# A change to a kernel

A Trainium2 kernel in raw Bass. Each change is traced through the code before it is run; then its result is given, and at the end why.

## The inputs

From the reference program:

~~~python
D_MODEL = 1024
BATCH = 1
SEQ = 256
DEPTH = 2
CHUNK = 64
N_META = 16
SB_HEADS = 8
SB_HEAD_DIM = 64
SB_WIDTH = SB_HEADS * SB_HEAD_DIM
CONV_CH = D_MODEL // 2
CONV_K = 31
D_FF = 2816
Q_BLOCK = 128
NORM_EPS = 1e-6
LN_EPS = 1e-5
IN_SIZES = [SB_WIDTH, SB_WIDTH, SB_WIDTH, CONV_CH, CONV_CH, D_MODEL, D_MODEL]
IN_SPLITS = [int(s) for s in np.cumsum(IN_SIZES)[:-1]]
IN_WIDTH = int(sum(IN_SIZES))
N_MIXERS = 4
RMS_EPS = 1e-6
D_FF_2 = ((8 * D_MODEL // 3 + 255) // 256) * 256
DA_HEAD_DIM = 64
DA_HEADS = D_MODEL // (2 * DA_HEAD_DIM)
DA_QBLOCK = 128
RT_HEADS = 4
RT_KEY_DIM = D_MODEL // RT_HEADS
RT_VAL_DIM = 2 * RT_KEY_DIM
RT_CHUNK = 128
SG_WIDTH = 3 * D_MODEL
SG_GROUPS = 8
SG_CHUNK = 128
LRU_WIDTH = ((4 * D_MODEL // 3 + 255) // 256) * 256
LRU_BLOCK = 128
LRU_BLOCKS = LRU_WIDTH // LRU_BLOCK
CONV_WIDTH = 4
RG_C = 8.0
_drawn_inputs = setup_inputs
def setup_inputs(seed=0):
    out = dict(first_inputs(seed))
    for name, value in second_inputs(seed + 1).items():
        if name != "x":
            out[name + "_2"] = value
    return out
def setup_inputs(seed=0):
    import zlib
    import numpy as np
    out = dict(_drawn_inputs(seed))
    spreads = {}
    factors = {'ffn1_norm_2': 3.791,
     'ffn2_norm_2': 5.923,
     'da_q_gain_2': 4.668,
     'da_k_gain_2': 5.247,
     'da_subln_2': 10.688,
     'rt_subln_2': 58.0}
    for name, (base, spread) in spreads.items():
        noise = np.random.default_rng([zlib.crc32(name.encode()), seed]).standard_normal(out[name].shape)
        drawn = base * np.exp(spread * noise) if base else spread * noise
        out[name] = __import__('jax').numpy.asarray(drawn.astype(out[name].dtype))
    for name, factor in factors.items():
        out[name] = (out[name] * factor).astype(out[name].dtype)
    return out
~~~

## The kernel

This version passes the check below. Parts that the changes do not touch are left out, as marked.

~~~python
import math
from contextlib import ExitStack
import numpy as np
import concourse.bass as bass
from concourse import mybir
D = 1024
KD = D // 128
META = 16
SEQ = 256
T = META + SEQ
FF = 2816
FT = FF // 128
# ... lines 13 to 15 left out
RING = 4
CONV_K = 31
CH = 4
SB_HEADS = 8
DA_HEADS = 8
RT_HEADS = 4
# ... lines 22 to 24 left out
PHASES = ["ffn", "mix", "ffn", "ffn", "mix", "ffn", "final", "ffn", "da", "ffn", "ffn", "rt", "ffn"]
FINAL = PHASES.index("final")
# ... lines 27 to 35 left out
def bases():
    out, p, p8, p11, a, f = [], 0, 0, 0, 0, 0
    for kind in PHASES:
        out.append(dict(P=p, P8=p8, P11=p11, A=a, F=f))
        for count, cols in STREAM[kind]:
# ... lines 41 to 43 left out
            else:
                p11 += count
# ... lines 46 to 49 left out
COLS = [c for kind in PHASES for count, c in STREAM[kind] for _ in range(count)]
LN_EXP, SILU = "natural_log_exp_and_others", "silu_and_others"
def first_col(y):
    return 0 if y <= LAST_MIX else META
def u_base(y):
    return KD * (y if y <= FINAL else y - 1)
S_TILES = [(0, 0, T), (128, T, T - 128), (256, T + T - 128, T - 256)]
SW = S_TILES[2][1] + S_TILES[2][2]
PLACE = [*range(12, 20), *range(4, 12), *range(0, 4), *range(28, 36), *range(20, 28)]
A_SLOT, B_SLOT, V_SLOT, Q_SLOT, K_SLOT, G_SLOT = 12, 16, 0, 4, 8, 20
# ... lines 60 to 65 stand in the diff
    n = sum(GATES_AT[:half])
    return range(20 + n, 20 + n + GATES_AT[half]) if half < len(GATES_AT) else range(0)
def build(nc, w8, w11, xT, small, cst, lam, outT):
# ... lines 69 to 74 left out
    with ctx:
# ... lines 76 to 83 left out
        u_hi = sb("u_hi", [128, KD, T], f32r)
# ... lines 85 to 91 left out
        mean_d, mean_512, mean_128, mean_64, ident, ones_f, tri_f = (consts[:, i, :] for i in range(7))
        ones_r = sb("ones_r", [128, 128], f32r)
        tri_r = sb("tri_r", [128, 128], f32r)
# ... lines 95 to 98 left out
        lam2 = sb("lam2", [128, 5])
# ... lines 100 to 104 left out
        def rt_gain(j):
            return sgain[:, C0 + 3 + j:C0 + 4 + j]
# ... lines 107 to 143 left out
            dp = sb("dp", [128, 2, 384], f32, area)
            dst = sb("dst", [128, 16], f32, area)
            dt1 = sb("dt1", [128, 384], f32, area)
            da_ = sb("da_", [128, 384], f32, area)
# ... lines 148 to 163 left out
            rdec = sb("rdec", [128, 384], f32, area)
            rat = sb("rat", [128, 384], f32, area)
            rat_hi = sb("rat_hi", [128, 384], f32r, area)
            rat_lo = sb("rat_lo", [128, 384], f32r, area)
            ro = sb("ro", [128, 16, SEQ], f32, area)
            rosq = sb("rosq", [128, 4, SEQ], f32, area)
            rro = sb("rro", [128, SEQ], f32, area)
# ... lines 171 to 175 left out
        bank = [ctx.enter_context(nc.psum_tensor(f"bank{i}", [128, 512], f32)) for i in range(8)]
        NORM = bank[7]
        raw_loaded = [sem(f"raw_loaded{i}") for i in range(RING)]
        hi_ready, lo_ready, panel_used = sem("hi_ready"), sem("lo_ready"), sem("panel_used")
        a_evac = sem("a_evac")
        h_done, u_hi_ready, u_ready = sem("h_done"), sem("u_hi_ready"), sem("u_ready")
# ... lines 182 to 185 left out
        gain_loaded, const_loaded, const_r = (sem(s) for s in ("gain_loaded", "const_loaded", "const_r"))
# ... lines 187 to 209 left out
        d_nmax, d_exps, d_rec, d_c1, d_t1, d_a_done = (
            sem(s) for s in ("d_nmax", "d_exps", "d_rec", "d_c1", "d_t1", "d_a_done"))
# ... lines 212 to 215 left out
        r_vt_full, r_v_hi, r_v_ready, r_qk_hi, r_qk_ready, r_s_full = (
            sem(s) for s in ("r_vt_full", "r_v_hi", "r_v_ready", "r_qk_hi", "r_qk_ready", "r_s_full"))
        r_dec, r_at_done, r_at_hi, r_at_ready, r_av_full, r_o_done = (
            sem(s) for s in ("r_dec", "r_at_done", "r_at_hi", "r_at_ready", "r_av_full", "r_o_done"))
        r_osq, r_osum, r_ro_done, r_on_done = (sem(s) for s in ("r_osq", "r_osum", "r_ro_done", "r_on_done"))
# ... lines 221 to 226 left out
        def products(pe, out, slot, k, x_hi, x_lo, first, last):
            w_h, w_l = whi[:, slot, k * 128:k * 128 + 128], wlo[:, slot, k * 128:k * 128 + 128]
            pe.matmul(out, w_h, x_hi, start=first, stop=False)
            pe.matmul(out, w_h, x_lo, start=False, stop=False)
            return pe.matmul(out, w_l, x_hi, start=False, stop=last)
        def act_split(act, n, it=0):
            if not isinstance(it, int) or n < PANELS:
                act.wait_ge(raw_loaded[n % RING], 16 * (n // RING + 1) + 16 * it)
                if n >= RING:
                    act.wait_ge(panel_used, n - RING + 1 + RING * it)
                act.activation(whi[:, n % RING, 0:COLS[n]], raw[:, n % RING, 0:COLS[n]],
                               ACT.Copy).then_inc(hi_ready, 1)
        def dve_split(dve, n, it=0):
            if not isinstance(it, int) or n < PANELS:
                dve.wait_ge(hi_ready, n + 1 + RING * it)
                dve.tensor_tensor(wlo[:, n % RING, 0:COLS[n]], raw[:, n % RING, 0:COLS[n]],
                                  whi[:, n % RING, 0:COLS[n]], ALU.subtract).then_inc(lo_ready, 1)
        def act_update(act, y, f):
            if y == FINAL or y == len(PHASES):
                return
            act.wait_ge(h_done, KD * y + f + 1)
            act.activation(u_hi[:, f, win(y)], h[:, f, win(y)], ACT.Copy,
                           scale=gain[:, y, f:f + 1]).then_inc(u_hi_ready, 1)
        def dve_update(dve, y, f):
# ... lines 251 to 253 left out
            dve.scalar_tensor_tensor(out=u_lo[:, f, win(y)], in0=h[:, f, win(y)],
                                     scalar=gain[:, y, f:f + 1], in1=u_hi[:, f, win(y)],
                                     op0=ALU.mult, op1=ALU.subtract).then_inc(u_ready, 1)
        def pool_update(pool, y):
            for f in range(KD):
                pool.wait_ge(h_done, KD * y + f + 1)
                if f == 0:
                    if y > 0:
                        pool.wait_ge(norm_full, y)
                    pool.tensor_tensor(ssq[:, win(y)], h[:, f, win(y)], h[:, f, win(y)],
                                       ALU.mult).then_inc(ssq_done, 1)
                else:
                    pool.wait_ge(ssq_done, KD * y + f)
                    pool.tensor_tensor(sq[:, win(y)], h[:, f, win(y)], h[:, f, win(y)],
                                       ALU.mult).then_inc(sq_done, 1)
                    pool.wait_ge(sq_done, (KD - 1) * y + f)
                    pool.tensor_tensor(ssq[:, win(y)], ssq[:, win(y)], sq[:, win(y)],
# ... lines 271 to 276 stand in the diff
            pe.wait_ge(ssq_done, KD * (y + 1))
            pe.matmul(NORM[:, 0:width(y)], mean_d, ssq[:, win(y)],
                      start=True, stop=True).then_inc(norm_full, 1)
        def act_norm(act, y):
            act.preload_act_table_set(LN_EXP)
            act.wait_ge(norm_full, y + 1)
            act_rsqrt(act, R[:, win(y)], NORM[:, 0:width(y)], rms_eps, log_done, y + 1, R_ready)
        def act_rsqrt(act, out, src, eps, log_done, count, done):
            act.activation(out, src, ACT.Ln, bias=eps).then_inc(log_done, 1)
            act.wait_ge(log_done, count)
# ... lines 287 to 290 left out
        def _(sp):
            def load_x(i):
                half = KD // 2
                sp.dma_start(proj[:, half * i:half * i + half, :],
# ... lines 295 to 300 stand in the diff
                        n = n0 + j
                        if not empty:
# ... lines 303 to 310 stand in the diff
                with sp.Fori(first, count // RING) as it:
                    group(it)
            for y, kind in enumerate(PHASES):
                b = BASE[y]
                n, d8 = b["P"], b["P8"]
                for count, cols in STREAM[kind]:
                    if cols == K8:
                        panels(n, count, w8, d8, cols)
                        d8 += count
                    else:
                        panels(n, count, w11, b["P11"], cols)
                    n += count
            for f in range(KD):
                sp.wait_ge(h_done, KD * len(PHASES) + f + 1)
                sp.dma_start(outT[f * 128:f * 128 + 128, :], h[:, f, META:T]).then_inc(stored, 16)
            sp.wait_ge(stored, 16 * KD)
        @block.tensor
# ... lines 328 to 333 stand in the diff
                        pe.wait_ge(lo_ready, n + 1 + RING * it)
# ... lines 335 to 355 stand in the diff
                        pe.wait_ge(h_done, KD * (y + 1) + j - 1 + group * it)
                        for q in range(per_tile):
                            n = n0 + per_tile * j + q
# ... lines 359 to 366 stand in the diff
            def mix(y, l):
                b = BASE[y]
                P, A = b["P"], b["A"]
                W2, N2 = win(y + 1), width(y + 1)
                flat = qk[:, :, :].rearrange("p a t -> p (a t)")
                def in_panel(j, it=0, cols=T):
                    pe.wait_ge(lo_ready, P + j + 1 + RING * it)
                    pe.wait_ge(a_evac, A + j - 3 + RING * it)
                    for k in range(KD):
                        if j == 0 and isinstance(it, int) and k in (0, KD - 2, KD - 1):
                            pe.wait_ge(u_ready, u_base(y) + (KD - 2 if k == 0 else k + 1))
                        mm = products(pe, bank[(A + j) % 4][:, 0:cols], (P + j) % RING, k, u_hi[:, k, T - cols:T],
                                      u_lo[:, k, T - cols:T], k == 0, k == KD - 1)
                    mm.then_inc(panel_used, 1)
                def scores(hd):
# ... lines 382 to 388 left out
                    for i, (s0, c0, w) in enumerate(S_TILES):
                        for n, (kt, qt) in enumerate(((0, 8), (0, 12), (4, 8))):
                            ks, qs = (kt + f) * T + s0, (qt + f) * T + s0
                            mm = pe.matmul(bank[6 + hd % 2][:, c0:c0 + w], flat[rows, ks:ks + 128],
                                           flat[rows, qs:qs + w], start=(i == 0 and n == 0),
# ... lines 394 to 399 stand in the diff
                        for f in range(4):
                            at = (V_SLOT + f) * T + s0
                            mm = pe.transpose(bank[bk][:, f * 128:f * 128 + 128], vf[:, at:at + 128], ident)
                        mm.then_inc(vt_full, 1)
# ... lines 404 to 409 stand in the diff
                    for n, lk in enumerate((lk_hi, lk_lo)):
                        for i, (s0, c0, w) in enumerate(S_TILES):
                            for i2, (s2, c2, w2) in enumerate(S_TILES[i:]):
                                at = c0 + s2 - s0
                                mm = pe.matmul(bank[4][:, at:at + w2], (ones_r if i2 else tri_r)[:, :],
                                               lk[:, c2:c2 + w2], start=(n == 0 and i == 0 and i2 == 0),
                                               stop=(n == 1), skip_group_check=True)
                    mm.then_inc(c_full, 1)
                def weighted_values(hd):
# ... lines 419 to 424 left out
                    for i, (s0, c0, w) in enumerate(S_TILES):
                        for n, (vv, at) in enumerate(((v_hi, at_hi), (v_hi, at_lo), (v_lo, at_hi))):
                            mm = pe.matmul(bank[5][:, s0:T], vv[:, i, cols], at[:, hd % 2, c0:c0 + w],
# ... lines 428 to 434 stand in the diff
                    in_panel(j)
                with pe.Fori(1, 5) as it:
                    for j in range(RING):
                        in_panel(j, it)
                for t in range(SB_HEADS + 2):
                    if t < SB_HEADS:
                        scores(t)
                    if t == SB_HEADS + 1:
                        pe.wait_ge(ysq_done, CH * (l + 1))
                        for c in range(CH):
                            mm = pe.matmul(bank[6][:, 0:N2], mean_512, cpad[:, c, CPAD:CPAD + N2],
                                           start=(c == 0), stop=(c == CH - 1))
                        mm.then_inc(var_full, 1)
# ... lines 448 to 461 left out
                for part in range(2):
                    for p in range(4):
# ... lines 464 to 470 left out
                        for ff in range(2):
                            g = A + 36 + 8 * part + 2 * p + ff
                            pe.wait_ge(a_evac, g - 3)
                            for k in range(4):
                                x_hi, x_lo = ((qk[:, k, W2], qk[:, KD + k, W2]),
                                              (ao_hi[:, k, W2], ao_lo[:, k, W2]))[part]
                                mm = products(pe, bank[g % 4][:, 0:N2], n % RING, 4 * ff + k, x_hi,
                                              x_lo, k == 0, k == 3)
                        mm.then_inc(panel_used, 1)
                out_proj(y, P + 44, 1, KD, lambda k: (qk[:, k, W2], qk[:, KD + k, W2]), m_ready,
                         KD * (l + 1), N2)
# ... lines 482 to 492 stand in the diff
                b = BASE[y]
                def out_tiles(f0, f1, k0, k1):
                    if k0 == 0:
                        pe.wait_ge(a_evac, b["A"] + 24)
                    pe.wait_ge(d_y_ready, k1)
                    for f in range(f0, f1):
# ... lines 499 to 501 left out
                        for k in range(k0, k1):
                            first = f % 2 == 0 and k == 0
                            w_h, w_l = (w[:, n % RING, k * 128:k * 128 + 128] for w in (whi, wlo))
                            for i, (w, x) in enumerate(((w_h, dy_hi), (w_h, dy_lo), (w_l, dy_hi))):
                                mm = pe.matmul(bank[f // 2][:, SEQ * (f % 2):SEQ * (f % 2) + SEQ], w, x[:, k, :],
# ... lines 507 to 510 left out
                for t in range(DA_HEADS + 3):
# ... lines 512 to 515 left out
                    if t >= 3:
# ... lines 517 to 520 left out
                        for i, (c0, t0) in enumerate(((0, 0), (256, 128))):
                            for n, (vv, aa) in enumerate(((dv_hi, dT_hi), (dv_hi, dT_lo), (dv_lo, dT_hi))):
                                mm = pe.matmul(bank[3][:, t0:SEQ], vv[:, hd % 2, 128 * i:128 * i + 128],
# ... lines 524 to 526 left out
                    if 1 <= t <= DA_HEADS:
                        pe.wait_ge(a_evac, b["A"] + 3 * t)
                        for i in range(2):
                            mm = pe.transpose(bank[2][:, 128 * i:128 * i + 128],
# ... lines 531 to 579 left out
            def rt(y):
                b = BASE[y]
                for t in range(RT_HEADS + 2):
                    for c in range(8):
# ... lines 584 to 589 left out
                        if c == 0:
# ... lines 591 to 593 left out
                            for i in range(2):
                                for f in range(4):
                                    mm = pe.transpose(bank[2 + i][:, f * 128:f * 128 + 128],
# ... lines 597 to 602 left out
                            for i, (s0, c0, w) in enumerate(((0, 0, 256), (128, 256, 128))):
                                for f in range(2):
                                    for n, (kk, qq) in enumerate(((rqk_hi, rqk_hi), (rqk_hi, rqk_lo), (rqk_lo, rqk_hi))):
                                        mm = pe.matmul(bank[6][:, c0:c0 + w], kk[:, p, 2 + f, s0:s0 + 128],
# ... lines 607 to 610 left out
                        if c == 4:
# ... lines 612 to 615 left out
                            for f in range(4):
                                for i, (c0, t0) in enumerate(((0, 0), (256, 128))):
                                    for n, (vv, aa) in enumerate(((rv_hi, rat_hi), (rv_hi, rat_lo), (rv_lo, rat_hi))):
                                        at = 256 * (f % 2) + t0
                                        mm = pe.matmul(bank[4 + f // 2][:, at:at + SEQ - t0],
                                                       vv[:, i, f * 128:f * 128 + 128], aa[:, c0:c0 + SEQ - t0],
                                                       start=(f % 2 == 0 and i == 0 and n == 0),
                                                       stop=(i == 1 and n == 2), skip_group_check=True)
                            mm.then_inc(r_av_full, 1)
                        if c == 7:
# ... lines 626 to 628 left out
                            for f in range(4):
                                mm = pe.matmul(bank[7][:, 0:SEQ], mean_512, rosq[:, f, :], start=(f == 0),
# ... lines 631 to 637 stand in the diff
                    ffn(y)
                elif kind == "mix":
# ... lines 640 to 647 left out
        @block.scalar
        def _(act):
# ... lines 650 to 661 stand in the diff
            def out_proj(y, n0, per_tile):
                for f in range(KD):
                    if per_tile == 1 and f < KD - 1:
                        act_split(act, n0 + f + RING)
                        act_update(act, y + 1, f)
                        continue
                    act_update(act, y + 1, f)
                    for q in range(per_tile):
                        act_split(act, n0 + per_tile * f + q + RING)
            def ffn(y):
                b, W = BASE[y], win(y)
                act_norm(act, y)
                def pair(it):
                    for p in range(2):
                        f, g, F = 2 * it + p, b["A"] + 2 * p, b["F"] + p
# ... lines 677 to 695 left out
            def mix(y, l):
                b = BASE[y]
                P, A, H = b["P"], b["A"], SB_HEADS * l
# ... lines 699 to 803 left out
            def da(y):
                b = BASE[y]
                P, A = b["P"], b["A"]
# ... lines 807 to 847 left out
            def rt(y):
                b = BASE[y]
                P, A = b["P"], b["A"]
# ... lines 851 to 854 left out
                for t in range(RT_HEADS + 2):
                    for c in range(8):
# ... lines 857 to 860 left out
                        if 1 <= t <= RT_HEADS and c == 0:
# ... lines 862 to 866 left out
                            act.activation(rdec[:, :], rdist[:, :], ACT.Exp,
                                           scale=math.log(1.0 - 2.0 ** (-5 - hd))).then_inc(r_dec, 1)
                        if t >= RT_HEADS:
                            act.wait_ge(a_evac, A + 8 * t + c + 1)
                            act.activation(rsg[:, c % 2, :], rg[:, c % 2, :], ACT.Silu).then_inc(r_silu, 1)
                        act_split(act, P + 8 * t + c + RING)
                        if j >= 1:
                            gated_hi(j - 1)
                        if t < RT_HEADS and c == 3:
                            act.wait_ge(a_evac, A + 8 * t + 4)
                            act.activation(rqk_hi[:, t % 2, :, :], rqk[:, t % 2, :, :], ACT.Copy).then_inc(r_qk_hi, 1)
                        if not 1 <= t <= RT_HEADS:
                            continue
                        hd = t - 1
                        if c == 0:
# ... lines 882 to 888 stand in the diff
                            act.wait_ge(r_o_done, 2 * (hd + 1))
                            act.activation(rosq[:, :, :], ro[:, 4 * hd:4 * hd + 4, :], ACT.Square).then_inc(r_osq, 1)
                gated_hi(15)
                out_proj(y, P + 48, 2)
            layer = 0
            for y, kind in enumerate(PHASES):
# ... lines 895 to 899 left out
                elif kind == "final":
                    act_norm(act, y)
                    act.wait_ge(lam_step, 2)
                    act.activation(lam2[:, 0:2], lam2[:, 0:2], ACT.Exp).then_inc(lam_exp, 1)
                    for f in range(KD):
                        act_update(act, y + 1, f)
# ... lines 906 to 910 left out
        def _(dve):
# ... lines 912 to 915 left out
            for i in range(2):
                dve.wait_ge(x_loaded[i], 16)
                for f in range(half * i, half * i + half):
# ... lines 919 to 931 stand in the diff
                    src = sources[f] if sources else bank[4 + f % 2][:, 0:N]
                    dve.wait_ge(panel_used, n0 + (f // 2 * 2 + 2 if sources and f < RING else per_tile * (f + 1)))
                    dve.scalar_tensor_tensor(out=h[:, f, W], in0=src, scalar=factor,
                                             in1=h[:, f, W], op0=ALU.mult, op1=ALU.add).then_inc(h_done, 1)
                    if per_tile == 1 and f > 0:
                        dve_update(dve, y + 1, f - 1)
                    if f == KD - 1:
                        dve_update(dve, y + 1, f)
                    for q in range(per_tile):
                        dve_split(dve, n0 + per_tile * f + q + RING)
                        if per_tile == 2 and q == 0 and f < KD - 1:
                            dve_update(dve, y + 1, f)
            def ffn(y):
                b, N, W = BASE[y], width(y), win(y)
                def tile(n, g, F, f, p, it, last):
# ... lines 947 to 962 left out
                        tile(b["P"] + 2 * p, b["A"] + 2 * p, b["F"] + p, 2 * it + p, p, it, False)
                for p in range(2):
                    f = FT - 2 + p
                    tile(b["P"] + 2 * f, b["A"] + 2 * f, b["F"] + f, f, p, 0, True)
                out_proj(y, b["P"] + 2 * FT, 2, 0.5, N)
            def mix(y, l):
                b = BASE[y]
                P, A, H = b["P"], b["A"], SB_HEADS * l
# ... lines 971 to 973 left out
                def read_out(j):
                    dve.wait_ge(panel_used, P + j + 1)
                    cols = T if j < 20 else N2
                    src, dst = bank[(A + j) % 4][:, 0:cols], proj[:, PLACE[j], T - cols:T]
                    if 8 <= j < 12:
                        dve.scalar_tensor_tensor(out=dst, in0=src, scalar=64 ** -0.5, in1=R[:, :],
                                                 op0=ALU.mult, op1=ALU.mult).then_inc(a_evac, 1)
                    else:
                        dve.tensor_tensor(dst, src, R[:, T - cols:T], ALU.mult).then_inc(a_evac, 1)
                    dve_split(dve, P + j + RING)
                def taps(count):
                    total, f0 = len(DVE_CONV) * CONV_K, T - N2
                    for i in range(state["tap"], min(state["tap"] + count, total)):
                        c, k = DVE_CONV[i % len(DVE_CONV)], i // len(DVE_CONV)
                        if k == 0:
                            dve.wait_ge(cin_done, CH * l + c + 1)
                            dve.tensor_scalar(cacc[:, c, W2], cpad[:, c, f0:T], conv_w(l, c, 0),
                                              conv_w(l, c, CONV_K), ALU.mult, ALU.add).then_inc(tap_done, 1)
                        else:
                            dve.wait_ge(tap_done, total * l + i - len(DVE_CONV) + 1)
                            dve.scalar_tensor_tensor(out=cacc[:, c, W2], in0=cpad[:, c, f0 + k:k + T],
# ... lines 995 to 1000 stand in the diff
                    if 5 <= j < 9:
                        c = j - 5
                        dve.wait_ge(b_gate, CH * l + c + 1)
                        dve.wait_ge(pad_done, l + 1)
                        dve.tensor_tensor(cpad[:, c, CPAD:CPAD + T], proj[:, B_SLOT + c, :],
                                          proj[:, A_SLOT + c, :], ALU.mult).then_inc(cin_done, 1)
# ... lines 1007 to 1097 left out
                out_proj(y, P + 44, 1, 1.0, N2)
            def da(y):
                b = BASE[y]
                P, A, W = b["P"], b["A"], win(y)
                slopes = [2.0 ** (-8.0 * (i + 1) / DA_HEADS) for i in range(DA_HEADS)]
                dve.wait_ge(lam_step, 5)
                dve.wait_ge(R_ready, y + 1)
                def read_out(j, dst):
                    dve.wait_ge(panel_used, P + j + 1)
                    dve.tensor_tensor(dst, bank[j % 2][:, 0:SEQ], R[:, W], ALU.mult).then_inc(a_evac, 1)
                    dve_split(dve, P + j + RING)
# ... lines 1109 to 1114 stand in the diff
                    if 1 <= t <= DA_HEADS:
                        hd = t - 1
                        dve.wait_ge(d_v_hi, hd + 1)
# ... lines 1118 to 1120 left out
                        for i, g in enumerate((q_gain, k_gain)):
                            dve.scalar_tensor_tensor(out=dn[:, i, :], in0=dqk[:, hd % 2, i, :], scalar=g,
                                                     in1=drq[:, i, :], op0=ALU.mult,
                                                     op1=ALU.mult).then_inc(d_n_done, 1)
                    if t < DA_HEADS:
                        read_out(3 * t + 1, dqk[:, t % 2, 1, :])
# ... lines 1127 to 1148 stand in the diff
                        dve.wait_ge(d_ro_done, t - 2)
                        dve.scalar_tensor_tensor(out=don[:, :], in0=do_[:, :], scalar=sub_gain, in1=dro[:, :],
                                                 op0=ALU.mult, op1=ALU.mult).then_inc(d_on_done, 1)
                    if 2 <= t <= DA_HEADS + 1:
# ... lines 1153 to 1155 left out
                    if 1 <= t <= DA_HEADS:
# ... lines 1157 to 1160 left out
                        for m in range(2):
                            dve.scalar_tensor_tensor(out=dsc[:, m, :], in0=dist[:, :], scalar=-slopes[hd],
                                                     in1=bank[6 + m][:, 0:384], op0=ALU.mult,
                                                     op1=ALU.add).then_inc(d_sc_done, 1)
                        dve.wait_ge(d_sc_done, 2 * (hd + 1))
                        dve.tensor_reduce(dst[:, 0:2], dsc[:, :, 0:128], AX.X, ALU.max).then_inc(d_max_done, 1)
                        dve.tensor_reduce(dst[:, 2:4], dsc[:, :, 128:384], AX.X, ALU.max).then_inc(d_max_done, 1)
                        dve.wait_ge(d_max_done, 2 * (hd + 1))
                        dve.tensor_scalar(dst[:, 4:8], dst[:, 0:4], -1.0, None, ALU.mult).then_inc(d_nmax, 1)
# ... lines 1170 to 1173 left out
                out_proj(y, P + 24, 1, 1.0, SEQ,
                         [bank[f // 2][:, SEQ * (f % 2):SEQ * (f % 2) + SEQ] if f < RING
                          else bank[4 + f % 2][:, 0:SEQ] for f in range(KD)])
            def rt(y):
# ... lines 1178 to 1183 stand in the diff
                    dve.tensor_tensor(rp[:, j % 2, :], ro[:, j, :], rsg[:, j % 2, :], ALU.mult).then_inc(r_p_done, 1)
                def gated_lo(j):
                    dve.wait_ge(r_y_hi, j + 1)
                    dve.tensor_tensor(ry_lo[:, j, :], rp[:, j % 2, :], ry_hi[:, j, :], ALU.subtract).then_inc(r_y_ready, 1)
# ... lines 1188 to 1194 stand in the diff
                        elif c >= 4:
                            dve.tensor_tensor(rv[:, c - 4, :], src, R[:, W], ALU.mult).then_inc(a_evac, 1)
                        else:
                            dve.scalar_tensor_tensor(out=rqk[:, t % 2, c, :], in0=src,
                                                     scalar=1.0 if c < 2 else 256 ** -0.5, in1=R[:, W],
                                                     op0=ALU.mult, op1=ALU.mult).then_inc(a_evac, 1)
                        if j >= 1:
                            gated(j - 1)
                        dve_split(dve, P + 8 * t + c + RING)
                        if j >= 1:
                            gated_lo(j - 1)
                        if t < RT_HEADS and c == 4:
                            dve.wait_ge(r_qk_hi, t + 1)
                            dve.tensor_tensor(rqk_lo[:, t % 2, :, :], rqk[:, t % 2, :, :], rqk_hi[:, t % 2, :, :],
                                              ALU.subtract).then_inc(r_qk_ready, 1)
# ... lines 1210 to 1231 stand in the diff
                            dve.wait_ge(r_av_full, hd + 1)
                            for i in range(2):
                                at = 4 * hd + 2 * i
                                dve.tensor_copy(ro[:, at:at + 2, :].rearrange("p a t -> p (a t)"),
# ... lines 1236 to 1238 left out
                out_proj(y, P + 48, 2, 1.0, SEQ)
            layer = 0
            for y, kind in enumerate(PHASES):
# ... lines 1242 to 1246 left out
                elif kind == "final":
# ... lines 1248 to 1251 left out
                    dve.tensor_scalar(sub_gain, sub_raw, 1.0 - LAM_INIT, None, ALU.mult).then_inc(lam_step, 1)
                    dve.tensor_scalar(q_gain, q_raw, 64 ** -0.5, None, ALU.mult).then_inc(lam_step, 1)
                    dve.wait_ge(R_ready, y + 1)
                    for f in range(KD):
                        dve.scalar_tensor_tensor(out=h[:, f, META:T], in0=h[:, f, META:T], scalar=gain[:, y, f:f + 1],
                                                 in1=R[:, META:T], op0=ALU.mult, op1=ALU.mult).then_inc(h_done, 1)
# ... lines 1258 to 1261 left out
                    dve.scalar_tensor_tensor(out=lam2[:, 2:3], in0=lam2[:, 1:2], scalar=LAM_INIT, in1=lam2[:, 0:1],
                                             op0=ALU.subtract, op1=ALU.subtract).then_inc(lam_step, 1)
                elif kind == "da":
                    da(y)
                else:
# ... lines 1267 to 1277 stand in the diff
                if kind in ("mix", "da", "rt"):
                    pool.wait_ge(panel_used, BASE[y]["P"])
                    at = {"mix": 7 * 128, "da": 7 * 128 + SW, "rt": 7 * 128 + SW + 384}[kind]
                    dst = {"mix": smask, "da": dist, "rt": rdist}[kind]
                    w = SW if kind == "mix" else 384
                    pool.dma_start(dst[:, :], cst[:, at:at + w]).then_inc(table_loaded, 16)
                    tables += 1
                if kind == "mix":
# ... lines 1286 to 1289 left out
                    def taps(count):
# ... lines 1291 to 1328 left out
CONST_LOADS = 3
# ... lines 1330 to 1340 left out
def kernel(**inputs):
# ... lines 1342 to 1346 left out
    def panels(w, tiles):
        K, F = w.shape
# ... lines 1349 to 1402 left out
~~~

## The check

Each version is built for the chip and then run in the instruction-level simulator with its race detector on. The run must end, and the outputs must be finite and agree with the reference within bounds. A version can fail by a data race, a semaphore race, a deadlock, NaN or inf, wrong values, a read of memory that it has not written, or a refusal by the build. The simulator fills memory that was never written with NaN and refuses most reads of bytes that still belong to an earlier tile.

## Change 1, to the kernel above

~~~diff
--- before.py
+++ after.py
@@ -60,6 +60,7 @@
 CPAD = CONV_K - 1
 DVE_CONV, DVE_TAPS, DVE_HEAD_TAPS = (0, 1), 2, 3
 POOL_CONV, POOL_TAPS, POOL_HEAD_TAPS = (2, 3), 3, 2
+FOUR_BANKS = 8 * (RT_HEADS + 1)
 TAP_RING = 4
 GATES_AT = [1] * 10 + [1, 0, 1, 0, 1, 0, 1, 1, 1, 0]
 def gate_panels(half):
@@ -271,6 +272,8 @@
                                        ALU.add).then_inc(ssq_done, 1)
         def norm_step(t):
             return 0 if t <= RT_HEADS else 1
+        def panel_bank(j):
+            return j % (2 if j < FOUR_BANKS else 4)
         def pe_norm(pe, y):
             if y == 0:
                 pe.wait_ge(gain_loaded, 32)
@@ -295,6 +298,7 @@
                              xT[D // 2 * i:D // 2 * (i + 1), :].rearrange("(f p) t -> p f t", p=128))\
                   .then_inc(x_loaded[i], 16)
             load_x(0)
+            load_x(1)
             def panels(n0, count, src, d0, cols):
                 def group(it, empty=False):
                     for j in range(RING):
@@ -303,8 +307,6 @@
                             sp.wait_ge(lo_ready, n - RING + 1 + RING * it)
                         sp.dma_start(raw[:, n % RING, 0:cols], src[d0 + j + RING * it, :, :])\
                           .then_inc(raw_loaded[n % RING], 16)
-                        if empty and j == 0:
-                            load_x(1)
                 first = 1 if n0 == 0 else 0
                 if first:
                     group(0, empty=True)
@@ -328,6 +330,7 @@
         def _(pe):
             def ffn(y):
                 b, N, W = BASE[y], width(y), win(y)
+                slow = y in (0, FINAL + 1)
                 def gate_up(it, norm=False):
                     for j in range(RING):
                         n, g = b["P"] + j, b["A"] + j
@@ -335,21 +338,21 @@
                         if g + RING * it >= RING if isinstance(it, int) else True:
                             pe.wait_ge(a_evac, g - 3 + RING * it)
                         for k in range(KD):
-                            if norm and j == 0 and y == 0:
-                                pe.wait_ge(u_ready, k + 1)
+                            if norm and j == 0 and slow:
+                                pe.wait_ge(u_ready, u_base(y) + k + 1)
                             elif norm and j == 0 and k in (0, KD - 2, KD - 1):
                                 pe.wait_ge(u_ready, u_base(y) + (KD - 2 if k == 0 else k + 1))
                             mm = products(pe, bank[g % 4][:, 0:N], n % RING, k, u_hi[:, k, W],
                                           u_lo[:, k, W], k == 0, k == KD - 1)
                         mm.then_inc(panel_used, 1)
-                        if norm and j == 0:
+                        if norm and j == (1 if slow else 0):
                             pe_norm(pe, y)
                 gate_up(0, norm=True)
                 with pe.Fori(1, 2 * FT // RING) as it:
                     gate_up(it)
                 out_proj(y, b["P"] + 2 * FT, 2, HALF, lambda k: (hid_hi[:, k, W], hid_lo[:, k, W]),
                          hid_ready, b["F"] + FT, N)
-            def out_proj(y, n0, per_tile, tiles, x, ready, count, N):
+            def out_proj(y, n0, per_tile, tiles, x, ready, count, N, lag=3):
                 group = RING // per_tile
                 with pe.Fori(0, KD // group) as it:
                     for j in range(group):
@@ -359,8 +362,8 @@
                             pe.wait_ge(lo_ready, n + 1 + RING * it)
                             for k in range(tiles):
                                 K, last = q * tiles + k, per_tile * tiles - 1
-                                if j == 0 and K in (0, last - 1, last):
-                                    pe.wait_ge(ready, count - (2 if K == 0 else last - K))
+                                if j == 0 and (K == 0 or K > last - lag):
+                                    pe.wait_ge(ready, count - (lag if K == 0 else last - K))
                                 mm = products(pe, bank[4 + j % 2][:, 0:N], n % RING, k, *x(K),
                                               K == 0, K == last)
                             mm.then_inc(panel_used, 1)
@@ -394,6 +397,7 @@
                                            stop=(n == 2), skip_group_check=True)
                     mm.then_inc(z_full, 1)
                 def transpose_v():
+                    pe.wait_ge(const_loaded, CONST_LOADS * 16)
                     pe.wait_ge(a_evac, A + 20)
                     vf = proj[:, :, :].rearrange("p a t -> p (a t)")
                     for i, (bk, (s0, _, _)) in enumerate(zip((4, 5, 7), S_TILES)):
@@ -404,6 +408,7 @@
                 def suffix_sums(hd):
                     pe.wait_ge(lk_ready, SB_HEADS * l + hd + 1)
                     if hd == 0:
+                        pe.wait_ge(const_r, 2)
                         pe.wait_ge(v_ready, 3 * (l + 1))
                     else:
                         pe.wait_ge(arg_done, SB_HEADS * l + hd)
@@ -428,7 +433,6 @@
                                            start=(i == 0 and n == 0), stop=(i == 2 and n == 2),
                                            skip_group_check=True)
                     mm.then_inc(o_full, 1)
-                pe.wait_ge(const_r, 2)
                 in_panel(0)
                 pe_norm(pe, y)
                 for j in range(1, 4):
@@ -482,11 +486,11 @@
             def in_panel2(y, j):
                 b = BASE[y]
                 pe.wait_ge(lo_ready, b["P"] + j + 1)
-                pe.wait_ge(a_evac, b["A"] + j - 1)
+                pe.wait_ge(a_evac, b["A"] + j - (1 if j < FOUR_BANKS else 3))
                 for k in range(KD):
                     if j == 0 and k in (0, KD - 2, KD - 1):
                         pe.wait_ge(u_ready, u_base(y) + (KD - 2 if k == 0 else k + 1))
-                    mm = products(pe, bank[j % 2][:, 0:SEQ], (b["P"] + j) % RING, k, u_hi[:, k, META:T],
+                    mm = products(pe, bank[panel_bank(j)][:, 0:SEQ], (b["P"] + j) % RING, k, u_hi[:, k, META:T],
                                   u_lo[:, k, META:T], k == 0, k == KD - 1)
                 mm.then_inc(panel_used, 1)
             def da(y):
@@ -631,7 +635,7 @@
                                                stop=(f == 3))
                             mm.then_inc(r_osum, 1)
                 out_proj(y, b["P"] + 48, 2, KD, lambda k: (ry_hi[:, k, :], ry_lo[:, k, :]), r_y_ready,
-                         16, SEQ)
+                         16, SEQ, lag=6)
             layer = 0
             for y, kind in enumerate(PHASES):
                 if kind == "ffn":
@@ -650,12 +654,12 @@
             act.dma_start(gain[:, :, :], small[:, 0:GAINS].rearrange("p (y f) -> p y f", f=KD))\
                .then_inc(gain_loaded, 16)
             act.dma_start(mean_d, cst[:, 0:128]).then_inc(gain_loaded, 16)
+            act.preload_act_table_set(LN_EXP)
             act.wait_ge(gain_loaded, 32)
-            for f in range(KD // 2):
+            for f in range(KD):
                 act_update(act, 0, f)
-            act_split(act, 0)
-            for f in range(KD // 2, KD):
-                act_update(act, 0, f)
+                if f == KD - 3:
+                    act_split(act, 0)
             for n in range(1, RING):
                 act_split(act, n)
             act.wait_ge(eps_set, 3)
@@ -882,7 +886,7 @@
                             for i in range(2):
                                 act.wait_ge(r_vt_full, 2 * hd + i + 1)
                                 act.activation(rv_hi[:, i, :], bank[2 + i][:, :], ACT.Copy).then_inc(r_v_hi, 1)
-                        if c == 2:
+                        if c == 1:
                             act.wait_ge(r_at_done, hd + 1)
                             act.activation(rat_hi[:, :], rat[:, :], ACT.Copy).then_inc(r_at_hi, 1)
                         if c == 5:
@@ -919,13 +923,10 @@
                     dve.tensor_copy(h[:, f, :], proj[:, f, :]).then_inc(h_done, 1)
                 for f in range(half * i, half * i + half):
                     dve_update(dve, 0, f)
-                if i == 0:
-                    dve_split(dve, 0)
+                    if f == KD - 3:
+                        dve_split(dve, 0)
             for n in range(1, RING):
                 dve_split(dve, n)
-            dve.wait_ge(const_loaded, CONST_LOADS * 16)
-            dve.tensor_copy(ones_r[:, :], ones_f).then_inc(const_r, 1)
-            dve.tensor_copy(tri_r[:, :], tri_f).then_inc(const_r, 1)
             def out_proj(y, n0, per_tile, factor, N, sources=None):
                 W = win(y if N == width(y) else y + 1)
                 for f in range(KD):
@@ -995,6 +996,10 @@
                                                      scalar=conv_w(l, c, k), in1=cacc[:, c, W2],
                                                      op0=ALU.mult, op1=ALU.add).then_inc(tap_done, 1)
                         state["tap"] = i + 1
+                if l == 0:
+                    dve.wait_ge(const_loaded, CONST_LOADS * 16)
+                    dve.tensor_copy(ones_r[:, :], ones_f).then_inc(const_r, 1)
+                    dve.tensor_copy(tri_r[:, :], tri_f).then_inc(const_r, 1)
                 dve.wait_ge(R_ready, y + 1)
                 for j in range(20):
                     read_out(j)
@@ -1109,6 +1114,22 @@
                 for t in range(DA_HEADS + 3):
                     if t < DA_HEADS:
                         read_out(3 * t, dqk[:, t % 2, 0, :])
+                    if 2 <= t <= DA_HEADS + 1:
+                        hd = t - 2
+                        dve.wait_ge(d_exps, 4 * (hd + 1))
+                        dve.reciprocal(dst[:, 12:16], dst[:, 8:12]).then_inc(d_rec, 1)
+                        dve.wait_ge(d_rec, hd + 1)
+                        dve.tensor_scalar(dst[:, 13:16:2], dst[:, 13:16:2], lam2[:, 2:3], None,
+                                          ALU.mult).then_inc(d_c1, 1)
+                        dve.wait_ge(d_c1, hd + 1)
+                        for i, (c0, w) in enumerate(((0, 128), (128, 256))):
+                            dve.tensor_scalar(dt1[:, c0:c0 + w], dp[:, 1, c0:c0 + w], dst[:, 13 + 2 * i:14 + 2 * i],
+                                              None, ALU.mult).then_inc(d_t1, 1)
+                        for i, (c0, w) in enumerate(((0, 128), (128, 256))):
+                            dve.wait_ge(d_t1, 2 * hd + i + 1)
+                            dve.scalar_tensor_tensor(out=da_[:, c0:c0 + w], in0=dp[:, 0, c0:c0 + w],
+                                                     scalar=dst[:, 12 + 2 * i:13 + 2 * i], in1=dt1[:, c0:c0 + w],
+                                                     op0=ALU.mult, op1=ALU.add).then_inc(d_a_done, 1)
                     if t >= 3:
                         dve.wait_ge(d_av_full, t - 2)
                         dve.tensor_copy(do_[:, :], bank[3][:, 0:SEQ]).then_inc(d_o_done, 1)
@@ -1127,22 +1148,6 @@
                     if 1 <= t <= DA_HEADS:
                         dve.wait_ge(d_n_hi, hd + 1)
                         dve.tensor_tensor(dn_lo[:, :, :], dn[:, :, :], dn_hi[:, :, :], ALU.subtract).then_inc(d_n_ready, 1)
-                    if 2 <= t <= DA_HEADS + 1:
-                        hd = t - 2
-                        dve.wait_ge(d_exps, 4 * (hd + 1))
-                        dve.reciprocal(dst[:, 12:16], dst[:, 8:12]).then_inc(d_rec, 1)
-                        dve.wait_ge(d_rec, hd + 1)
-                        dve.tensor_scalar(dst[:, 13:16:2], dst[:, 13:16:2], lam2[:, 2:3], None,
-                                          ALU.mult).then_inc(d_c1, 1)
-                        dve.wait_ge(d_c1, hd + 1)
-                        for i, (c0, w) in enumerate(((0, 128), (128, 256))):
-                            dve.tensor_scalar(dt1[:, c0:c0 + w], dp[:, 1, c0:c0 + w], dst[:, 13 + 2 * i:14 + 2 * i],
-                                              None, ALU.mult).then_inc(d_t1, 1)
-                        for i, (c0, w) in enumerate(((0, 128), (128, 256))):
-                            dve.wait_ge(d_t1, 2 * hd + i + 1)
-                            dve.scalar_tensor_tensor(out=da_[:, c0:c0 + w], in0=dp[:, 0, c0:c0 + w],
-                                                     scalar=dst[:, 12 + 2 * i:13 + 2 * i], in1=dt1[:, c0:c0 + w],
-                                                     op0=ALU.mult, op1=ALU.add).then_inc(d_a_done, 1)
                     if t < DA_HEADS:
                         read_out(3 * t + 2, dv[:, :])
                     if t >= 3:
@@ -1178,6 +1183,9 @@
                 b = BASE[y]
                 P, A, W = b["P"], b["A"], win(y)
                 dve.wait_ge(R_ready, y + 1)
+                def normed(f):
+                    dve.scalar_tensor_tensor(out=ro[:, f, :], in0=ro[:, f, :], scalar=rt_gain(f), in1=rro[:, :],
+                                             op0=ALU.mult, op1=ALU.mult).then_inc(r_on_done, 1)
                 def gated(j):
                     dve.wait_ge(r_silu, j + 1)
                     dve.wait_ge(r_on_done, 4 * (j // 4 + 1))
@@ -1188,7 +1196,7 @@
                 for t in range(RT_HEADS + 2):
                     for c in range(8):
                         j = 8 * (t - RT_HEADS) + c
-                        src = bank[c % 2][:, 0:SEQ]
+                        src = bank[panel_bank(8 * t + c)][:, 0:SEQ]
                         dve.wait_ge(panel_used, P + 8 * t + c + 1)
                         if t >= RT_HEADS:
                             dve.tensor_tensor(rg[:, c % 2, :], src, R[:, W], ALU.mult).then_inc(a_evac, 1)
@@ -1210,22 +1218,22 @@
                         if 2 <= t and c == norm_step(t):
                             hd = t - 2
                             dve.wait_ge(r_ro_done, hd + 1)
-                            for f in range(4 * hd, 4 * hd + 4):
-                                dve.scalar_tensor_tensor(out=ro[:, f, :], in0=ro[:, f, :], scalar=rt_gain(f), in1=rro[:, :],
-                                                         op0=ALU.mult, op1=ALU.mult).then_inc(r_on_done, 1)
+                            for f in range(4 * hd, 4 * hd + (4 if t <= RT_HEADS else 1)):
+                                normed(f)
+                        if t > RT_HEADS and 2 <= c <= 4:
+                            normed(4 * (t - 2) + c - 1)
                         if not 1 <= t <= RT_HEADS:
                             continue
                         hd = t - 1
                         if c == 1:
+                            dve.wait_ge(r_s_full, hd + 1)
+                            dve.wait_ge(r_dec, hd + 1)
+                            dve.tensor_tensor(rat[:, :], bank[6][:, 0:384], rdec[:, :], ALU.mult).then_inc(r_at_done, 1)
                             for i in range(2):
                                 dve.wait_ge(r_v_hi, 2 * hd + i + 1)
                                 dve.tensor_tensor(rv_lo[:, i, :], bank[2 + i][:, :], rv_hi[:, i, :],
                                                   ALU.subtract).then_inc(r_v_ready, 1)
                         if c == 2:
-                            dve.wait_ge(r_s_full, hd + 1)
-                            dve.wait_ge(r_dec, hd + 1)
-                            dve.tensor_tensor(rat[:, :], bank[6][:, 0:384], rdec[:, :], ALU.mult).then_inc(r_at_done, 1)
-                        if c == 3:
                             dve.wait_ge(r_at_hi, hd + 1)
                             dve.tensor_tensor(rat_lo[:, :], rat[:, :], rat_hi[:, :], ALU.subtract).then_inc(r_at_ready, 1)
                         if c == 5:
@@ -1267,11 +1275,11 @@
                     rt(y)
         @block.gpsimd
         def _(pool):
+            pool_update(pool, 0)
             pool.dma_start(consts[:, 1:7, :], cst[:, 128:7 * 128].rearrange("p (a c) -> p a c", c=128))\
                 .then_inc(const_loaded, 16)
             pool.dma_start(sgain[:, :], small[:, GAINS:GAINS + SMALLS]).then_inc(const_loaded, 16)
             pool.dma_start(lam_in[:, :, :], lam.partition_broadcast(128)).then_inc(const_loaded, 16)
-            pool_update(pool, 0)
             layer = 0
             tables = 0
             for y, kind in enumerate(PHASES):
~~~

### Trace

1. Hunks, in order.
   - `FOUR_BANKS = 8 * (RT_HEADS + 1)` = 40; `panel_bank(j)` is `j % 2` below 40, else `j % 4`.
   - `load_x(1)` is issued straight after `load_x(0)` (proj, `x_loaded[1]`).
   - PE `ffn`: for y in (0, 7) `u_ready` is waited per k, and `pe_norm` follows panel 1.
   - PE `out_proj`: new `lag` (3, and 6 from `rt`).
   - `const_loaded`/`const_r` waits move into `transpose_v`, `suffix_sums` and DVE `mix`.
   - `in_panel2`: `a_evac` offset 1 or 3, and the bank from `panel_bank`.
   - ACT and DVE start-up: split 0 moves to f == 5; a table preload is added.
   - `rt`: `rat_hi` at c 1, `rat` at c 1, `rat_lo` at c 2, head 3's norm spread over c 1 to 4.
   - `da`: the `d_exps` block moves ahead of the `d_av_full` wait.
   - Pool: `pool_update(pool, 0)` comes before its three DMAs.

2. Start-up. Each half of x has its own semaphore, `x_loaded[i]`, and DVE waits 16 on each, so the earlier issue mixes nothing. ACT emits u_hi 0..5, split 0, then u_hi 6, 7. On DVE, `f == KD - 3` is 5, which falls in i = 1's range 4..7, so split 0 happens once. Its `hi_ready` comes from ACT after f = 5, and ACT's f = 4, 5 need only `h_done`, which DVE gives before its update loop. No cycle.

3. Does `pe_norm` after panel 1 deadlock? At y = 0 panels 0 and 1 have g = 0, 1, below RING, so no `a_evac` wait precedes. Their splits come before `act_norm`. At y = 7, panel 1 waits `a_evac` A-2, met by earlier phases. `u_base(7)` = 8 * 6 = 48; phases 0..5 give 48 updates, since `act_update` returns at y == FINAL, so k waits 49..56. These counts agree.

4. `lag`. With lag 3, K = 0 waits count-3; K from last-2 on waits its own exact value; K up to last-3 needs at most count-3. For `rt`, last = 15, count = 16, lag 6: K = 0 waits 10, covering K = 0..9; K = 10 waits 16 - 5 = 11; K = 15 waits 16. Every operand is covered.

5. Constants. `ident` is read in `transpose_v` behind `const_loaded` 48. `ones_r` and `tri_r` are read in `suffix_sums` behind `const_r` 2 at hd 0; DVE makes both at l == 0 before its first `read_out`. `mean_d` has `gain_loaded`. The new Pool order waits only on `h_done` and its own counts, because `norm_full` is asked for only when y > 0. Pool's own first read of `sgain` in `mix` is in left-out lines.

6. `rt` norms at t = 5: c = 1 does f = 12, then c = 2, 3, 4 do 4 * 3 + c - 1 = 13, 14, 15. `gated(12)` runs at c = 5 and waits `r_on_done` 16; the sixteenth is emitted at c = 4. `gated(8)`..`gated(11)` wait 12, given at t = 4, c = 0. Consistent.

7. `rat` at c 1: DVE waits `r_s_full` and `r_dec`, then writes. Previous readers of rat are `rat_hi` (DVE waited `r_at_hi`) and DVE's own subtract, whose result reached PE's product before DVE's `r_av_full` wait at the previous c 5. That same wait frees `rat_hi`/`rat_lo`. ACT's `rv_hi` is at c 0, ahead of its `r_at_done` wait, so DVE's `r_v_hi` wait is not circular.

8. `da` block. Moving it ahead of `d_av_full` removes one protection of `da_`: its prior head must be transposed before the overwrite. Where PE's transposes are read back (DVE 1153-1155) and where ACT does the exponentials (807-847) is left out, so this hazard and a possible cycle through `d_exps` cannot be settled from print.

9. Banks in `in_panel2`. For j < 40, `a_evac >= A + j - 1` means panels 0..j-2 have been read; bank j % 2 was last used by panel j-2. Example j = 38: wait A+37 covers panel 36. Closed. For steady j >= 44, the wait A+j-3 covers panels 0..j-4, and bank j % 4 was last used by j-4. Closed.

10. The boundary, j = 40 (t = 5, c = 0). `panel_bank(40)` = 0. The previous user of bank 0 is panel 38, as 38 % 2 = 0. Panel 36 also used it, but is not the last. Reading 38 out is complete at `a_evac` = A+39. The line now gives `b["A"] + j - 3` = A+37, covering panels 0..36 only. For j = 41: bank 1, previous user 39, needs A+40, waits A+38. Panels 42 and 43 take banks 2 and 3, last used for the v transposes, which DVE and ACT consumed at t = 4.

11. Does another wait order panel 40 behind DVE's read of panel 38?
   - `lo_ready` P+41: DVE does `dve_split(dve, P + 8 * t + c + RING)`, so split P+40 comes at 8t+c = 36, after panel 36's read only.
   - The preceding panel 39 waited A+38: panels 0..37.
   - The c == 7 sums of t = 4 read `rosq`, which ACT writes after `r_o_done` 8; DVE emits that at t = 4, c = 5, after reading panel 37 and before panel 38.
   - The c 4 products need `rat_lo` from c 2, earlier still.
   Nothing printed reaches DVE's c = 6 read. The fronts of the PE loop at 584-589 and the guard at 591-593 are left out, but the printed uses (transposes, scores, products, sums) belong to heads 0..3 at t = 1..4.

12. Consequence: PE's first product of panel 40, `start=first`, writes bank 0 columns 0..255 while DVE's `tensor_tensor(rg[:, c % 2, :], src, ...)` for panel 38 may still read them. Panel 39's 24 matmuls usually leave time, yet time is not order. The Trainium skill's PSUM page says a TensorE write and a VectorE read of one bank and quadrant must be guarded by semaphore, and that the hardware does not arbitrate. Panel 41 against 39 has the same gap.

13. Weighing. Start-up, lag, constants and norm counts close on printed lines. The `da` reorder remains open on left-out lines. The definite finding is the switch from two to four banks at j = 40, where offset 3 assumes panels 36 and 37 were the last users of banks 0 and 1, whereas 38 and 39 were. A race detector should report PE's write against DVE's read in PSUM, ahead of any wrong value. Forecast: a data race in `rt`.

Verdict before the run: it fails with a data race (chance of passing: 13 in 100).

### Result

The version failed with a data race.

~~~text
PsumBankConflict: PSUM bank conflict (core 0): PE WRITE(bank0) and the earlier DVE READ(bank0) both use PSUM bank 0, partitions 0-31, and nothing orders them: the earlier instruction is DVE instruction #2083 and engine PE is only synchronized with DVE instructions through #2082.
Prior Instruction I-15937 : DVE TensorTensor wait:S[panel_used]>=595 out=[dt.float32@rg_set:[[512, 128], [1, 256]]] in=[dt.float32@bank0_set:[[512, 128], [1, 256]], dt.float32@R_set+16:[[272, 128], [1, 256]]] op=AluOpType.mult  update:S[a_evac]++1
Current Instruction I-9170 :  PE Matmult wait:S[a_evac]>=473 out=[dt.float32@bank0_set:[[512, 128], [1, 256]]] in=[dt.float32r@u_hi_set+16:[[2176, 128], [1, 256]], dt.float32r@whi_set:[[5632, 128], [1, 128]]] start_tensor_calc=True stop_tensor_calc=False tile_size=(128, 128) tile_position=(0, 0) 
~~~

## Trying a fix

Steps 10 and 11 found this fault. With P = 556 and A = 436, DVE's `panel_used` 595 is P+39, its read of panel 38; PE's `a_evac` 473 is A+37, panel 40's wait. Panels 40 and 41 need offset 1.

~~~diff
--- before.py
+++ after.py
@@ -487,5 +487,5 @@
                 b = BASE[y]
                 pe.wait_ge(lo_ready, b["P"] + j + 1)
-                pe.wait_ge(a_evac, b["A"] + j - (1 if j < FOUR_BANKS else 3))
+                pe.wait_ge(a_evac, b["A"] + j - (1 if j < FOUR_BANKS + 2 else 3))
                 for k in range(KD):
                     if j == 0 and k in (0, KD - 2, KD - 1):
~~~

Panel 40 now waits A+39 and panel 41 waits A+40, so DVE has read panels 38 and 39. From 44 on, offset 3 still covers the bank's last panel. No deadlock should arise, since both waits equal the old kernel's and those reads need no later panel. Banks 2 and 3 at panels 42 and 43 likely rest on the earlier `r_v_ready` order. The main risk is a fault later in `rt`, such as the spread norms or `lag=6`, that this one hid. Chance of passing: 88 in 100.

The patched version passed the check.

The patched version passed, though it was not run on a chip. The patch cures the fault: panels 40 and 41 wait for the reads of 38 and 39. It gives up only the looser wait at those two panels, the one the fault lay in; the four-bank rotation stays. The forecast's order for banks 2 and 3 leans on left-out lines, but the printed waits give one too: panels 42 and 43 wait for A+39 and A+40, which DVE gives after its `rv_lo` reads at t = 4, c = 1, and those waited for ACT's `rv_hi`. The pass raised no fault there, nor in the spread norms or `lag=6`, but tested none alone.

## Why change 1 failed

An offset of 3 guards a panel's bank by itself only if no panel after j-4 has used the bank; an offset of 1 suits a rotation of two. Before change 1, `bank[j % 2]` with `a_evac` at `A + j - 1` protected every panel. The rule is in the message and in the Trainium skill's page "PSUM — Partial Sum Buffer". A chip could report a collision or read wrong data (not run).

The trace in hindsight. Step 10 decided it: it took the last user of each bank across the switch and compared the wait with that panel's read. Step 11 held as well: it found that the sums order PE only behind DVE's work before that read, which agrees with how far the message says PE was synchronized.

Step 8 rested on left-out lines; the patched version keeps the `da` reorder, so the check finds no fault there. Steps 5 and 11 also leaned partly on unprinted lines. The second gap, named at the end of step 12, is closed in the patched version; the failing run stopped before it.

To carry over. When a PSUM rotation changes length partway through a sequence, find the last user of each bank for the first trips after the switch; the new wait distance is sure to hold only once the new rotation has gone round.
